# A change to a kernel

A Trainium2 kernel in Tile for eight cores. Each change is traced through the code before it is run; then its result is given, and at the end why.

## The inputs

From the reference program:

~~~python
D_MODEL = 1024
BATCH = 1
SEQ = 1024
DEPTH = 2
N_META = 16
GRID_W = 64
N_MIXERS = 3
RMS_EPS = 1e-6
NA_HEADS = 16
NA_HEAD_DIM = D_MODEL // NA_HEADS
WIN_H = 8
WIN_W = 16
COL_QBLOCK = WIN_W
COL_KBLOCK = 2 * WIN_W
GQA_Q_HEADS = 16
GQA_KV_HEADS = 4
GQA_HEAD_DIM = D_MODEL // GQA_Q_HEADS
Q_BLOCK = 128
ROPE_THETA = 10000.0
ML_HEADS = 4
ML_QK_DIM = D_MODEL // (2 * ML_HEADS)
ML_V_DIM = D_MODEL // ML_HEADS
ML_CHUNK = 64
FFN_RAW = -(-8 * D_MODEL // 3)
FFN_HIDDEN = -(-FFN_RAW // 256) * 256
kernel_name = 'hybrid_natten_gqa_mlstm_encoder'
_drawn_inputs = setup_float32
def setup_float32(seed: int = 0) -> dict:
    key = jax.random.key(0)
    ks = jax.random.split(key, 24)
    f32 = jnp.float32
    n_a = len(range(0, DEPTH, N_MIXERS))
    n_b = len(range(1, DEPTH, N_MIXERS))
    n_c = len(range(2, DEPTH, N_MIXERS))
    def w(k, shape, fan_in):
        return jax.random.normal(k, shape, f32) * (fan_in ** -0.5)
    def gain(k, shape):
        return 1.0 + 0.05 * jax.random.normal(k, shape, f32)
    gqa_cols = (GQA_Q_HEADS + 2 * GQA_KV_HEADS) * GQA_HEAD_DIM
    ml_cols = 2 * ML_HEADS * ML_QK_DIM + 2 * ML_HEADS * ML_V_DIM + 4 * ML_HEADS
    ib = 0.1 * jax.random.normal(ks[15], (n_c, 2, ML_HEADS), f32)
    fb = jnp.linspace(3.0, 6.0, ML_HEADS, dtype=f32) + 0.1 * jax.random.normal(ks[16], (n_c, 2, ML_HEADS), f32)
    c_gate_bias = jnp.stack([ib[:, 0], fb[:, 0], ib[:, 1], fb[:, 1]], axis=1)
    return {
        'x': jax.random.normal(ks[0], (BATCH, SEQ, D_MODEL), f32),
        'meta_tokens': jax.random.normal(ks[1], (N_META, D_MODEL), f32),
        'norm_mix': gain(ks[2], (DEPTH, D_MODEL)),
        'norm_ffn': gain(ks[3], (DEPTH, D_MODEL)),
        'norm_final': gain(ks[4], (D_MODEL,)),
        'a_w_qkv': w(ks[5], (n_a, D_MODEL, 3 * D_MODEL), D_MODEL),
        'a_rel_bias': 0.5 * jax.random.normal(ks[6], (n_a, NA_HEADS, 2 * WIN_H - 1, 2 * WIN_W - 1), f32),
        'a_meta_bias': 0.1 * jax.random.normal(ks[7], (n_a, NA_HEADS, N_META), f32),
        'a_w_o': w(ks[8], (n_a, D_MODEL, D_MODEL), D_MODEL),
        'b_w_qkv': w(ks[9], (n_b, D_MODEL, gqa_cols), D_MODEL),
        'b_q_norm': gain(ks[10], (n_b, GQA_HEAD_DIM)),
        'b_k_norm': gain(ks[11], (n_b, GQA_HEAD_DIM)),
        'b_w_o': w(ks[12], (n_b, D_MODEL, D_MODEL), D_MODEL),
        'c_w_in': w(ks[13], (n_c, D_MODEL, ml_cols), D_MODEL),
        'c_gate_bias': c_gate_bias,
        'c_out_norm': gain(ks[14], (n_c, ML_HEADS * ML_V_DIM)),
        'c_w_o': w(ks[17], (n_c, ML_HEADS * ML_V_DIM, D_MODEL), ML_HEADS * ML_V_DIM),
        'ffn_w1': w(ks[18], (DEPTH, D_MODEL, FFN_HIDDEN), D_MODEL),
        'ffn_w3': w(ks[19], (DEPTH, D_MODEL, FFN_HIDDEN), D_MODEL),
        'ffn_w2': w(ks[20], (DEPTH, FFN_HIDDEN, D_MODEL), FFN_HIDDEN),
    }
def setup_float32(seed=0):
    import zlib
    import numpy as np
    out = dict(_drawn_inputs(seed))
    spreads = {}
    factors = {'norm_mix': 3.271, 'a_meta_bias': 8.0, 'b_q_norm': 8.0, 'b_k_norm': 8.0}
    for name, (base, spread) in spreads.items():
        noise = np.random.default_rng([zlib.crc32(name.encode()), seed]).standard_normal(out[name].shape)
        drawn = base * np.exp(spread * noise) if base else spread * noise
        out[name] = __import__('jax').numpy.asarray(drawn.astype(out[name].dtype))
    for name, factor in factors.items():
        out[name] = (out[name] * factor).astype(out[name].dtype)
    return out
def setup_inputs():
    return {k: jnp.asarray(v).astype(jnp.bfloat16) for k, v in setup_float32(0).items()}
~~~

## The kernel

This version passes the check below. Parts that the changes do not touch are left out, as marked.

~~~python
import numpy as np
import ml_dtypes
import concourse.bass as bass
from concourse import mybir
from concourse.masks import make_identity
ALL = ("core_a", "core_b", "hbm")
BF, FH, F32 = mybir.dt.bfloat16, mybir.dt.float16, mybir.dt.float32
ACTF = mybir.ActivationFunctionType
ALU = mybir.AluOpType
AX = mybir.AxisListType
GROUPS = [list(range(8))]
EPS = 1e-6
NP = (64, 66)
# ... lines 14 to 16 left out
HT = (128, 128, 96)
# ... lines 18 to 26 left out
def _mask_table():
    out = np.zeros((128, 3, 736), np.float32)
    for v, (j, ks) in enumerate(((0, 0), (1, 8), (3, 32))):
        col = 0
        for half in range(2):
            nr, r0 = HALF_NR[half], HALF_R0[half]
            for g, i, xk in ((g, i, x) for g in range(4) for i in range(nr) for x in range(8)):
                    kr, kc = r0 + i, ks + 8 * g + xk
                    for p in range(128):
                        r, c = 8 * half + p // 16, 16 * j + p % 16
                        rs = min(max(r - 4, 0), 8)
                        qs = min(max(c - 8, 0), 48)
# ... lines 39 to 57 left out
def kernel(tc, ins, outs):
# ... lines 59 to 66 left out
    def after(later, earlier, info=SYNC):
# ... lines 68 to 75 left out
    ):
        nat_cm = tc.sbuf_pool(name="nat", bufs=1)
        nat = nat_cm.__enter__()
        def mm(dtype=F32, n=512):
            return pmm.tile([128, n], dtype, name="mm", tag="mm")
        def sa_(dtype=F32, n=512):
            return ps1.tile([128, n], dtype, name="s1", tag="s1")
        def sb_(dtype=F32, n=512):
            return ps2.tile([128, n], dtype, name="s2", tag="s2")
        turn = [0]
# ... lines 86 to 114 left out
        idb = per.tile([128, 128], BF, name="idb")
        nc.vector.tensor_copy(idb[:], idf[:])
        idh = per.tile([128, 128], FH, name="idh")
        nc.vector.tensor_copy(idh[:], idf[:])
        onesd = per.tile([128, 128], BF, name="onesd")
        nc.gpsimd.memset(onesd[:], 1.0 / 1024.0)
        epst = per.tile([128, 1], F32, name="epst")
# ... lines 122 to 125 left out
        hT = [per.tile([128, 8, n], F32, name=f"hT{p}") for p, n in enumerate(NP)]
        gT = per.tile([128, 40], F32, name="gT")
        xps = []
        for p in range(2):
            ps = pmm.tile([128, 512], BF, name="xps", tag="mm")
            for k in range(8):
                nc.tensor.transpose(ps[:, 64 * k:64 * k + 64], xt[p][:, k * 128:(k + 1) * 128], idb[0:64, 0:64])
            xps.append(ps)
        mps = ps1.tile([128, 64], BF, name="mps", tag="s1")
        nc.tensor.transpose(mps[:, 16:56], gn[:], idb[0:40, 0:40])
        for k in range(8):
            nc.tensor.transpose(mps[:, 2 * k:2 * k + 2], mt[0:2, k * 128:(k + 1) * 128], idb[0:2, 0:2])
        xv = [ps[:].rearrange("p (k t) -> p k t", k=8) for ps in xps]
        for ks in (slice(0, 4), slice(4, 8)):
            nc.vector.tensor_copy(hT[0][:, ks, :], xv[0][:, ks, :])
        nc.vector.tensor_copy(gT[:], mps[:, 16:56])
# ... lines 142 to 171 stand in the diff
            for _ in range(reps):
                nc.tensor.matmul(ps[:, 0:cols], lhsT=idb[:], rhs=rhs, start=True, stop=True)
# ... lines 174 to 187 stand in the diff
                                 start=k == 0, stop=k == 7)
            return ps[0:m, 0:4 * n].rearrange("d (r t) -> d r t", t=n)
        def residual(norm, g, terms):
            p, n = norm.p, norm.n
            ps = acc()
            for m in range(4):
                tl = terms(4 * g + m)
# ... lines 195 to 201 stand in the diff
            for _ in gen:
                pass
        def out_terms(w, ain):
            return lambda m: [(w[:, k, 128 * m:128 * m + 128], ain[:, k, :]) for k in range(8)]
# ... lines 206 to 219 stand in the diff
                return e
            def send(self, cc, sem, p, part):
                sl, mp = ((slice(0, 2), 128), (slice(2, 3), 96))[part]
                ga, gt = self.ga[p][0:mp, sl], self.gt[p][0:mp, sl]
                inc = cc.remote_dma_broadcast_einops(ga, gt, remote_sem=sem, rearrange="R p a S t -> S p a R t")
# ... lines 225 to 231 stand in the diff
                        load(e)
                    if t >= 1 and rh == 1:
# ... lines 234 to 251 stand in the diff
            r = residual(n1, 0, t1)
            next(r)
            n0.rstd()
            between(0, n0)
            run(r)
            run(residual(n1, 1, t1))
            n1.rstd()
            between(1, n1)
            behind()
        def gated(gate, out, in_):
            d = nc.sync.dma_start(out=out, in_=in_)
            if gate is not None:
                after(d, gate)
            return d
        def up_loads(i):
            w1 = per.tile([128, 8, 352], BF, name=f"w1_{i}", tag="w1")
            w3 = per.tile([128, 8, 352], BF, name=f"w3_{i}", tag="w3")
            return (w1, w3), [(w1[:], ins["ffn_w1"][i].rearrange("(k p) f -> p k f", p=128)),
                              (w3[:], ins["ffn_w3"][i].rearrange("(k p) f -> p k f", p=128))]
        def wo_loads(name, src):
            w = per.tile([128, 8, 1024], BF, name=name, tag="wo")
            sv = src[0].rearrange("(k p) f -> p k f", p=128)
            return w, [(w[:, k:k + 4], sv[:, k:k + 4]) for k in range(0, 8, 4)]
        def down_loads(i):
            w2 = per.tile([128, 3, 8, 1024], BF, name=f"w2_{i}", tag="w2")
            src = ins["ffn_w2"][i].rearrange("(r z) f -> z r f", z=352)
            return w2, [(w2[0:HT[t], t, r:r + 4], src[128 * t:128 * t + HT[t], r:r + 4]) for t in range(3) for r in (0, 4)]
        uall = new_uall()
        tflip = nat.tile([46, 63], BF, name="tflip")
        nc.gpsimd.tensor_scalar(tflip[:], tpad[:, ::-1], -1.0, 0.0, op0=ALU.mult, op1=ALU.add)
        nc.sync.dma_start(out=tpad_dram[:, :, :].rearrange("h r c -> (h r) c"), in_=tflip[:])
        with tc.collective(replica_groups=GROUPS, shared_outs=[uall[:]], sems=2) as cc:
            norms = [Norm(p, 0) for p in range(2)]
            for p in range(2):
                for g in range(2):
                    norms[p].squares(g)
                if p == 0:
                    norms[0].rstd()
# ... lines 290 to 296 stand in the diff
        td = tpad_dram[:, :, :]
        for a in range(8):
            src = bass.AP(td.tensor, (7 - a) * 63, [[1, 16], [1449, 2], [1, 993]])
            nc.sync.dma_start(out=mexp[16 * a:16 * a + 16, :, :], in_=src)
        msk = nat.tile([128, 3, 736], BF, name="msk")
        nc.sync.dma_start(out=msk[:], in_=mask_dram[:, :, :])
        nmb = nat.tile([128, 2, 16], BF, name="nmb")
        nc.gpsimd.tensor_scalar(nmb[:], mbb[:], -1.0, 0.0, op0=ALU.mult, op1=ALU.add)
        bia = nat.tile([128, 2, 4, 768], BF, name="bia")
        def bias_tile(eng, half, j, h):
# ... lines 307 to 313 left out
            dst = bia[:, h, j, off:off + nr * 32].rearrange("p (g a b) -> p g a b", g=4, b=8)
# ... lines 315 to 330 left out
        for p in range(2):
            for s in (2, 1, 0):
                for rh in range(2):
                    ps = project(uall, lambda k: wa[:, k, s, :], 128, p, rh)
                    c0, m0 = 512 * p + 256 * rh, 1024 + 8 * rh
# ... lines 336 to 339 left out
                    elif s == 0:
                        for h in range(2):
                            d = slice(64 * h, 64 * h + 64)
                            qv = qz[d, h, 512 * p:512 * p + 512].rearrange("d (j r c) -> d r j c", j=4, c=16)[:, 4 * rh:4 * rh + 4]
                            sv = ps[d, :, 0:64].rearrange("d r (j c) -> d r j c", c=16)
# ... lines 345 to 350 left out
                    else:
                        for half in range(2):
# ... lines 353 to 356 left out
                            q0, i0, cnt = rows[0][0], rows[0][1], len(rows)
                            dv = vT[half][:, :, i0:i0 + cnt, :].rearrange("d g r c -> d r g c")
                            sv = ps[:, q0:q0 + cnt, 0:64].rearrange("d r (g c) -> d r g c", c=8)
# ... lines 360 to 366 left out
        wo0, loads = wo_loads("wo_0", ins["a_w_o"])
# ... lines 368 to 370 left out
        w2, w2_loads = down_loads(0)
# ... lines 372 to 374 left out
        def v_chunks(half, jj):
            vf = vT[half][:].rearrange("d g r c -> d (g r c)")
            vps = sb_(FH, 1024)
            for j in (jj, jj + 1):
                base = KS[j] // 8 * HALF_NR[half] * 8
                for c, (c0, c1) in enumerate(chunks[half]):
                    o = (3 * (j - jj) + c) * 128
                    nc.tensor.transpose(vps[0:c1 - c0, o:o + 128], vf[:, base + c0:base + c1], idh[:])
                if half == 0:
                    o = (3 * (j - jj) + 2) * 128
                    nc.tensor.transpose(vps[96:112, o:o + 128], vTm[:], idh[:])
            vv = vps[:, 0:768].rearrange("p (j c d) -> p j c d", c=3, d=128)
            if half == 0:
                nc.vector.tensor_copy(vch[:, 0, jj:jj + 2, 0:2, :], vv[:, :, 0:2, :])
                nc.scalar.copy(vch[0:112, 0, jj:jj + 2, 2, :], vv[0:112, :, 2, :])
            else:
                nc.vector.tensor_copy(vch[:, 1, jj:jj + 2].rearrange("p j c d -> p (j c d)"), vps[:, 0:768])
        def v_meta():
            vps = sb_(FH, 1024)
# ... lines 394 to 409 stand in the diff
            if half == 2:
                nc.tensor.matmul(ps[0:16, 0:16], lhsT=qz[:, h, 1024:1040], rhs=kT[:, 1024:1040], start=True, stop=True)
                np_, n, bias = 16, 16, nmb[0:16, h, :]
            else:
                nr, r0 = HALF_NR[half], HALF_R0[half]
                np_, n = 128, nr * 32 + 16
                lq = qz[:, h, 512 * half + 128 * j:512 * half + 128 * j + 128]
                nc.tensor.matmul(ps[:, 0:nr * 32], lhsT=lq, rhs=kgrid[:, KS[j] // 8:KS[j] // 8 + 4, r0:r0 + nr, :], start=True, stop=True)
                nc.tensor.matmul(ps[:, nr * 32:n], lhsT=lq, rhs=kT[:, 1024:1040], start=True, stop=True)
                bias = bia[:, h, j, 368 * half:368 * half + n]
            z = nat.tile([128, 400], F32, name="z", bufs=3)
# ... lines 421 to 429 stand in the diff
            nc.vector.reciprocal(mx[0:np_, 3:4], mx[0:np_, 2:3])
            nc.gpsimd.tensor_scalar(pt[0:np_, 0:n], pt[0:np_, 0:n], mx[0:np_, 3:4], 0.0, op0=ALU.mult, op1=ALU.add)
        def key_chunks(half):
            return {0: ((0, 128), (128, 256), (256, 368)), 1: ((0, 128), (128, 256), (256, 384), (384, 400)), 2: ((0, 16),)}[half]
        def t_flip(i):
            half, j, h = tiles[i]
            pt, np_, n = pts.pop(i)
            pc = key_chunks(half)
            pps = sb_(FH, 1024)
            psb = nat.tile([128, 4, 128], FH, name="psb", bufs=3)
            psbs[i] = psb
            for c, (c0, c1) in enumerate(pc):
                nc.tensor.transpose(pps[0:c1 - c0, 128 * c:128 * c + np_], pt[0:np_, c0:c1], idh[0:np_, 0:np_])
            if half == 2:
                nc.vector.tensor_copy(psb[0:16, 0, 0:16], pps[0:16, 0:16])
                return
            lastn = pc[-1][1] - pc[-1][0]
            nf = len(pc) - 1
            nc.vector.tensor_copy(psb[:, 0:nf, :].rearrange("p a b -> p (a b)"), pps[:, 0:128 * nf])
            nc.scalar.copy(psb[0:lastn, nf, :], pps[0:lastn, 128 * nf:128 * nf + 128])
        def t_values(i):
# ... lines 451 to 457 left out
            nq = 16 if half == 2 else 128
# ... lines 459 to 462 left out
            if h == 1:
                if half == 2:
                    nc.scalar.copy(ao[1][:, :, 64:66], op[:, 0:16].rearrange("p (s t) -> p s t", t=2))
                else:
                    nc.scalar.copy(ao[half][:, :, 16 * j:16 * j + 16], op[:, 0:128].rearrange("p (s c) -> p s c", c=16))
        uall = new_uall()
        wb = per.tile([128, 8, 256], BF, name="wb")
        bsrc = ins["b_w_qkv"][0].rearrange("(k p) c -> p k c", p=128)
        kvh = pid // 2
        qkn = per.tile([2, 64], BF, name="qkn")
        w2_loads += [
# ... lines 474 to 477 left out
            (qkn[1:2, :], ins["b_k_norm"][:, :]),
        ]
        def ffn_load(e, k=2):
            for _ in range(k):
# ... lines 482 to 508 stand in the diff
                    send_heads(cc, cc.sems[0], ain[0], ao[0])
                if i in (14, 15):
                    run(residual(nm[0], i - 14, out_terms(wo0, ain[0])))
# ... lines 512 to 518 stand in the diff
                    gated(e, *w2_loads.pop(0))
            send_heads(cc, cc.sems[2], ain[1], ao[1])
            f = finish_mixer(cc, uall, up0, nm[1], wo0, ain[1])
        nat_cm.__exit__(None, None, None)
        gqa_cm = tc.sbuf_pool(name="gqa", bufs=1, reuse_waits="tile")
        gq_ = gqa_cm.__enter__()
        rope = gq_.tile([128, 2, 1040], F32, name="rope")
        w2_loads.append((rope[0:64], rope_dram[:, :, :]))
        ffn_rest(f, 3, ffn_load)
        assert not w2_loads
        wo1, loads = wo_loads("wo_1", ins["b_w_o"])
        up1, l2 = up_loads(1)
        late = loads + l2
        blk = gq_.tile([128, 128], BF, name="blk")
# ... lines 533 to 539 stand in the diff
        vaug = gq_.tile([128, 9, 128], FH, name="vaug")
        nc.gpsimd.memset(vaug[:, :, 64:128], 1.0)
        vT2 = gq_.tile([128, 1040], FH, name="vT2")
        qkT = sb_(BF, 512)
        nc.tensor.transpose(qkT[0:64, 0:2], qkn[0:2, :], idb[0:2, 0:2])
        gq = per.tile([128, 2], F32, name="gq")
        for half in range(2):
            d = slice(64 * half, 64 * half + 64)
            nc.vector.tensor_scalar(gq[d, 0:1], qkT[0:64, 0:1], 0.125, None, op0=ALU.mult)
            nc.vector.tensor_copy(gq[d, 1:2], qkT[0:64, 1:2])
        perm = gq_.tile([128, 128], FH, name="perm")
        pv, iv = (t[:].rearrange("p (g s c) -> p g s c", s=2, c=16) for t in (perm, idh))
        for b in range(2):
            nc.vector.tensor_copy(pv[:, :, b, :], iv[:, :, 1 - b, :])
        ropek = gq_.tile([64, 2, 1040], F32, name="ropek")
# ... lines 555 to 559 left out
        class Unit:
            def __init__(self, q, p, rh):
                self.q, self.p, self.rh, self.n = q, p, rh, NP[p]
                self.m = 128 if q else 64
                self.c0, self.w = 512 * p + 4 * rh * NP[p], 4 * NP[p]
            def project(self, uall):
                n, m, w = self.n, self.m, self.w
                cols = slice(0, 128) if self.q else slice(128, 256)
                self.ps = project(uall, lambda k: wb[:, k, cols], 128, self.p, self.rh).rearrange("d r t -> d (r t)")
                self.sq = wk.tile([128, 264], BF, name="rsq", bufs=2)
                self.gate = nc.scalar.activation(self.sq[0:m, 0:w], self.ps[0:m], ACTF.Square)
                tab = (rope if self.q else ropek)[0:m, :, self.c0:self.c0 + w]
                self.ab = gq_.tile([128, 2, 264], FH, name="rab", bufs=3)
                nc.vector.tensor_tensor(self.ab[0:m, :, 0:w], self.ps[0:m].unsqueeze(1).to_broadcast([m, 2, w]), tab, op=ALU.mult)
            def turn(self):
                m, w = self.m, self.w
                ss = sb_()
                nc.tensor.matmul(ss[0:m, 0:w], lhsT=blk[0:m, 0:m], rhs=self.sq[0:m, 0:w], start=True, stop=True)
                rl = gq_.tile([128, 264], F32, name="rrl", bufs=1)
                nc.scalar.activation(rl[0:m, 0:w], ss[0:m, 0:w], ACTF.Ln, bias=epst[0:m])
                self.rs = gq_.tile([128, 264], F32, name="rrs", bufs=2)
                nc.scalar.activation(self.rs[0:m, 0:w], rl[0:m, 0:w], ACTF.Exp, scale=-0.5)
                if not self.q:
                    nc.scalar.copy(vT2[64:128, self.c0:self.c0 + w], self.ps[64:128])
                self.rot = acc()
                nc.tensor.matmul(self.rot[0:m, 0:w], lhsT=idh[0:m, 0:m], rhs=self.ab[0:m, 0, 0:w], start=True, stop=False)
                nc.tensor.matmul(self.rot[0:m, 0:w], lhsT=perm[0:m, 0:m], rhs=self.ab[0:m, 1, 0:w], start=False, stop=True)
            def place(self):
                n, w = self.n, self.w
                if not self.q:
                    nc.vector.tensor_tensor(ka[0:64, self.c0:self.c0 + w], self.rot[0:64, 0:w], self.rs[0:64, 0:w], op=ALU.mult)
                    return
                rv, sv = (t[:, 0:w].rearrange("d (r t) -> d r t", t=n) for t in (self.rot, self.rs))
                for h in range(2):
# ... lines 594 to 694 stand in the diff
                warm(acc, 1)
            units[i - 1].turn()
            if i >= 2:
                units[i - 2].place()
            if i == 3:
                warm(acc, 6)
        units[4].place()
        units[5].turn()
        warm(acc, 2)
        vps = sb_(FH, 1024)
# ... lines 705 to 743 stand in the diff
        ffn_rest(f, 3)
        every = per.tile([64, 2, 2, 8, 512], BF, name="every", tag="uall")
# ... lines 746 to 765 stand in the diff
~~~

## The check

Each version is built for the chip and then run in the instruction-level simulator with its race detector on. The run must end, and the outputs must be finite and agree with the reference within bounds. A version can fail by a data race, a semaphore race, a deadlock, NaN or inf, wrong values, a read of memory that it has not written, or a refusal by the build. The simulator fills memory that was never written with NaN and refuses most reads of bytes that still belong to an earlier tile. Tile gives a tile its slot at its first write; tiles of one tag take their slots in the order in which the code first writes them, while other ready work may be reordered; a deadlock over slots is found when the kernel is built.

## Change 1, to the kernel above

~~~diff
--- before.py
+++ after.py
@@ -142,30 +142,51 @@
         nc.vector.tensor_copy(hT[1][:, :, 64:66], mps[:, 0:16].rearrange("p (k t) -> p k t", k=8))
         for ks in (slice(0, 4), slice(4, 8)):
             nc.vector.tensor_copy(hT[1][:, ks, 0:64], xv[1][:, ks, :])
+        def vol(shape, size, name):
+            t = wk.tile([128, size], FH, name=name, bufs=1)
+            n = int(np.prod(shape))
+            dims = " ".join("abc"[:len(shape)])
+            return t[:, 0:n].rearrange(f"p ({dims}) -> p {dims}", **dict(zip("abc", shape)))
         class Norm:
-            def __init__(self, p, gcol):
-                self.p, self.n, self.gcol = p, NP[p], gcol
-                self.sq = wk.tile([128, 8, self.n], BF, name=f"sq{p}", bufs=1)
-                self.hg = wk.tile([128, 8, self.n], F32, name=f"hg{p}", bufs=1)
+            def __init__(self, p, gcol, n=None):
+                self.p, self.n, self.gcol = p, n or NP[p], gcol
+                self.sq = wk.tile([128, 8, NP[p]], BF, name=f"sq{p}", bufs=1)[:, :, 0:self.n]
+                self.hg = wk.tile([128, 8, NP[p]], F32, name=f"hg{p}", bufs=1)[:, :, 0:self.n]
             def squares(self, g):
                 ks = slice(4 * g, 4 * g + 4)
-                nc.scalar.activation(self.sq[:, ks, :], hT[self.p][:, ks, :], ACTF.Square)
+                nc.scalar.activation(self.sq[:, ks, :], hT[self.p][:, ks, 0:self.n], ACTF.Square)
                 gv = gT[:, self.gcol + 4 * g:self.gcol + 4 * g + 4].unsqueeze(2).to_broadcast([128, 4, self.n])
-                nc.gpsimd.tensor_tensor(self.hg[:, ks, :], hT[self.p][:, ks, :], gv, op=ALU.mult)
+                nc.gpsimd.tensor_tensor(self.hg[:, ks, :], hT[self.p][:, ks, 0:self.n], gv, op=ALU.mult)
             def rstd(self):
                 n = self.n
                 ss = mm()
                 for k in range(8):
                     nc.tensor.matmul(ss[:, 0:n], lhsT=onesd[:], rhs=self.sq[:, k, :], start=k == 0, stop=k == 7)
-                lg = wk.tile([128, n], F32, name=f"lg{self.p}", bufs=1)
-                nc.scalar.activation(lg[:], ss[:, 0:n], ACTF.Ln, bias=epst[:])
-                nc.scalar.activation(ss[:, 128:128 + n], lg[:], ACTF.Exp, scale=-0.5)
+                lg = wk.tile([128, NP[self.p]], F32, name=f"lg{self.p}", bufs=1)[:, 0:n]
+                nc.scalar.activation(lg, ss[:, 0:n], ACTF.Ln, bias=epst[:])
+                nc.scalar.activation(ss[:, 128:128 + n], lg, ACTF.Exp, scale=-0.5)
                 self.rs = ss[:, 128:128 + n]
-            def result(self, dtype, name, cols=None):
-                w = cols or self.n
-                u = wk.tile([128, 8, w], dtype, name=f"{name}{self.p}", bufs=1)
-                self.last = nc.vector.tensor_tensor(u[:], self.hg[:, :, 0:w], self.rs[:, 0:w].unsqueeze(1).to_broadcast([128, 8, w]), op=ALU.mult)
+            def result(self):
+                u = vol([8, self.n], 8 * NP[self.p], f"u{self.p}")
+                self.last = nc.vector.tensor_tensor(u, self.hg, self.rs.unsqueeze(1).to_broadcast([128, 8, self.n]), op=ALU.mult)
                 return u
+        class FinalNorm(Norm):
+            def __init__(self, p, gcol, n):
+                super().__init__(p, gcol, n)
+                self.hgb = vol([8, n], 8 * NP[p], f"u{p}").bitcast(BF)
+            def squares(self, g):
+                ks = slice(4 * g, 4 * g + 4)
+                nc.scalar.activation(self.sq[:, ks, :], hT[self.p][:, ks, 0:self.n], ACTF.Square)
+                gv = gT[:, self.gcol + 4 * g:self.gcol + 4 * g + 4].unsqueeze(2).to_broadcast([128, 4, self.n])
+                nc.gpsimd.tensor_tensor(self.hgb[:, ks, :], hT[self.p][:, ks, 0:self.n], gv, op=ALU.mult)
+            def rstd(self):
+                ss = mm()
+                for k in range(8):
+                    nc.tensor.matmul(ss[0:64, 0:1], lhsT=self.sq[:, k, :], rhs=onesd[:, 0:1], start=k == 0, stop=k == 7)
+                lg = wk.tile([64, 2], F32, name=f"lgt{self.p}", bufs=1)
+                nc.scalar.activation(lg[:, 0:1], ss[0:64, 0:1], ACTF.Ln, bias=epst[0:64])
+                nc.scalar.activation(lg[:, 1:2], lg[:, 0:1], ACTF.Exp, scale=-0.5)
+                self.rt = lg[:, 1:2]
         def warm(tile_of, reps, cols=512):
             ps = tile_of()
             rhs = idb[:].unsqueeze(1).to_broadcast([128, cols // 128, 128])
@@ -174,14 +195,14 @@
         def new_uall():
             return per.tile([128, 2, 8, 8, 66], FH, name="uall", tag="uall")
         def send_u(cc, sem, uall, p, u):
-            dst = uall[:, p, :, :, 0:NP[p]]
-            inc = cc.remote_dma_broadcast_einops(dst, u[:], remote_sem=sem, repeat="R p k t -> S p R k t")
+            dst = uall[:, p, :, :, 0:u.shape[2]]
+            inc = cc.remote_dma_broadcast_einops(dst, u, remote_sem=sem, repeat="R p k t -> S p R k t")
             cc.wait_inc(sem, inc, acquire=[dst])
         def send_heads(cc, sem, ain, ao):
-            inc = cc.remote_dma_broadcast_einops(ain[:], ao[:], remote_sem=sem, rearrange="R p S t -> S p R t")
-            cc.wait_inc(sem, inc, acquire=[ain[:]])
-        def project(uall, lhs, m, p, rh):
-            n = NP[p]
+            inc = cc.remote_dma_broadcast_einops(ain, ao, remote_sem=sem, rearrange="R p S t -> S p R t")
+            cc.wait_inc(sem, inc, acquire=[ain])
+        def project(uall, lhs, m, p, rh, n=None):
+            n = n or NP[p]
             ps = acc()
             for k in range(8):
                 nc.tensor.matmul(ps[0:m, 0:4 * n], lhsT=lhs(k), rhs=uall[:, p, 4 * rh:4 * rh + 4, k, 0:n],
@@ -195,7 +216,7 @@
                 for i, (l, r) in enumerate(tl):
                     nc.tensor.matmul(ps[:, n * m:n * m + n], lhsT=l, rhs=r, start=i == 0, stop=i == len(tl) - 1)
                 yield
-            hv = hT[p][:, 4 * g:4 * g + 4, :]
+            hv = hT[p][:, 4 * g:4 * g + 4, 0:n]
             nc.vector.tensor_tensor(hv, ps[:, 0:4 * n].rearrange("p (m t) -> p m t", t=n), hv, op=ALU.add)
             norm.squares(g)
         def run(gen):
@@ -206,14 +227,13 @@
         def down_terms(w2, ga):
             return lambda m: [(w2[0:HT[t], t, r, 128 * m:128 * m + 128], ga[0:HT[t], t, r, :]) for t in range(3) for r in range(8)]
         class Ffn:
-            def __init__(self, uall, w1, w3):
-                self.uall, self.w1, self.w3 = uall, w1, w3
-                self.gt = [wk.tile([128, 3, 8, n], FH, name=f"gt{p}", bufs=1) for p, n in enumerate(NP)]
-                self.ga = [wk.tile([128, 3, 8, n], FH, name=f"ga{p}", bufs=1) for p, n in enumerate(NP)]
+            def __init__(self, uall, w1, w3, sizes):
+                self.uall, self.w1, self.w3, self.sizes = uall, w1, w3, sizes
+                self.gt, self.ga = ([vol([3, 8, n], 24 * NP[p], f"{g}{p}") for p, n in enumerate(sizes)] for g in ("gt", "ga"))
             def group(self, p, t, rh):
-                m, n = HT[t], NP[p]
-                a = project(self.uall, lambda k: self.w1[:, k, 128 * t:128 * t + m], m, p, rh)
-                b = project(self.uall, lambda k: self.w3[:, k, 128 * t:128 * t + m], m, p, rh)
+                m, n = HT[t], self.sizes[p]
+                a = project(self.uall, lambda k: self.w1[:, k, 128 * t:128 * t + m], m, p, rh, n)
+                b = project(self.uall, lambda k: self.w3[:, k, 128 * t:128 * t + m], m, p, rh, n)
                 s = wk.tile([128, 4, 66], F32, name="silu", bufs=2)
                 e = nc.scalar.activation(s[0:m, :, 0:n], a, ACTF.Silu)
                 nc.vector.tensor_tensor(self.gt[p][0:m, t, 4 * rh:4 * rh + 4, :], b, s[0:m, :, 0:n], op=ALU.mult)
@@ -225,7 +245,7 @@
                 cc.wait_inc(sem, inc, acquire=[ga])
         def ffn_rest(f, first, load=None):
             groups = [(p, t, rh) for p in range(2) for t in range(3) for rh in range(2)][first:]
-            with tc.collective(replica_groups=GROUPS, shared_outs=[g[:] for g in f.ga], sems=4) as cc:
+            with tc.collective(replica_groups=GROUPS, shared_outs=f.ga, sems=4) as cc:
                 for p, t, rh in groups:
                     e = f.group(p, t, rh)
                     if load:
@@ -234,18 +254,18 @@
                         f.send(cc, cc.sems[2 * p + t - 1], p, t - 1)
             nc.scalar.preload_act_table_set("natural_log_exp_and_others")
         def finish_mixer(cc, uall, up, norm, wo, ain1):
-            f = Ffn(uall, *up)
+            f = Ffn(uall, *up, (NP[0], norm.n))
             f.group(0, 0, 0)
+            f.group(0, 0, 1)
             for g in range(2):
                 run(residual(norm, g, out_terms(wo, ain1)))
-            f.group(0, 0, 1)
             nc.scalar.preload_act_table_set("natural_log_exp_and_others")
             norm.rstd()
             f.group(0, 1, 0)
-            send_u(cc, cc.sems[3], uall, 1, norm.result(FH, "u"))
+            send_u(cc, cc.sems[3], uall, 1, norm.result())
             return f
-        def down(f, w2, gcol, between, behind):
-            n0, n1 = Norm(0, gcol), Norm(1, gcol)
+        def down(f, w2, gcol, between, behind, kind=Norm):
+            n0, n1 = (kind(p, gcol, f.sizes[p]) for p in range(2))
             t0, t1 = down_terms(w2, f.ga[0]), down_terms(w2, f.ga[1])
             run(residual(n0, 0, t0))
             run(residual(n0, 1, t0))
@@ -290,7 +310,7 @@
             norms[1].rstd()
             warm(sb_, 9)
             for p in range(2):
-                u = norms[p].result(FH, "u")
+                u = norms[p].result()
                 send_u(cc, cc.sems[p], uall, p, u)
         after(load_wa(0), norms[0].last)
         mexp = nat.tile([128, 2, 993], BF, name="mexp")
@@ -394,16 +414,16 @@
             nc.tensor.transpose(vps[0:16, 0:128], vTm[:], idh[:])
             nc.scalar.copy(vm[:], vps[0:16, 0:128])
         kgrid = kT[:, 0:1024].rearrange("d (r g c) -> d g r c", g=8, c=8)
-        def new_ao(p):
-            return wk.tile([128, 8, NP[p]], FH, name=f"ao{p}", bufs=1)
-        def new_ain(p):
-            return wk.tile([128, 8, NP[p]], FH, name=f"ain{p}", bufs=1)
+        def new_ao(p, n=None):
+            return vol([8, n or NP[p]], 8 * NP[p], f"ao{p}")
+        def new_ain(p, n=None):
+            return vol([8, n or NP[p]], 8 * NP[p], f"ain{p}")
         ao = [new_ao(p) for p in range(2)]
         ain = [new_ain(p) for p in range(2)]
         tiles = [(0, j, h) for j in range(4) for h in range(2)] + [(1, j, h) for j in range(4) for h in range(2)]
         tiles.insert(9, (2, 0, 0))
         tiles.insert(12, (2, 0, 1))
-        ops, pts, mxs_, psbs = {}, {}, {}, {}
+        ops, pts, mxs_, psbs, zs = {}, {}, {}, {}, {}
         def t_scores(i):
             half, j, h = tiles[i]
             ps = sa_()
@@ -421,9 +441,11 @@
             mx = nat.tile([128, 4], F32, name="mx", bufs=6)
             pt = nat.tile([128, 400], FH, name="pt", bufs=6)
             nc.vector.tensor_tensor_reduce(z[0:np_, 0:n], ps[0:np_, 0:n], bias, 1.0, 3.0e38, ALU.add, ALU.min, mx[0:np_, 0:1])
-            e = nc.scalar.activation(pt[0:np_, 0:n], z[0:np_, 0:n], ACTF.Exp, bias=mx[0:np_, 0:1], scale=-1.0, accum_out=mx[0:np_, 2:3])
-            pts[i], mxs_[i] = (pt, np_, n), mx
-            return e
+            pts[i], mxs_[i], zs[i] = (pt, np_, n), mx, z
+        def t_exp(i):
+            pt, np_, n = pts[i]
+            mx = mxs_[i]
+            return nc.scalar.activation(pt[0:np_, 0:n], zs.pop(i)[0:np_, 0:n], ACTF.Exp, bias=mx[0:np_, 0:1], scale=-1.0, accum_out=mx[0:np_, 2:3])
         def t_scale(i):
             pt, np_, n = pts[i]
             mx = mxs_.pop(i)
@@ -482,27 +504,25 @@
                 if w2_loads:
                     o, s_ = w2_loads.pop(0)
                     gated(e, o, s_)
-        with tc.collective(replica_groups=GROUPS, shared_outs=[ain[0][:], ain[1][:], uall[:]], sems=4) as cc:
+        with tc.collective(replica_groups=GROUPS, shared_outs=[ain[0], ain[1], uall[:]], sems=4) as cc:
             nm = [Norm(p, 16) for p in range(2)]
-            v_chunks(0, 0)
-            v_chunks(0, 2)
             T = len(tiles)
             for i in range(T + 4):
                 if i < T:
-                    e = t_scores(i)
-                    if i in (0, 2):
-                        o, s_ = w2_loads.pop(0)
-                        gated(e, o, s_)
-                if i < T:
-                    warm(mm, 1, 512 if i < 4 else 256)
+                    t_scores(i)
+                    warm(mm, 1, 256)
                 if 1 <= i <= T:
                     t_scale(i - 1)
-                if i in (1, 2):
-                    v_chunks(1, 2 * i - 2)
+                if 0 <= i - 3 < T:
+                    t_flip(i - 3)
+                if i < T:
+                    e = t_exp(i)
+                    if i in (0, 2):
+                        gated(e, *w2_loads.pop(0))
+                if i < 4:
+                    v_chunks(i // 2, i % 2 * 2)
                 if i == 3:
                     v_meta()
-                if 0 <= i - 3 < T:
-                    t_flip(i - 3)
                 if i >= 4:
                     t_values(i - 4)
                 if i == 11:
@@ -512,7 +532,7 @@
                 if i == 16:
                     nm[0].rstd()
                 if i == 17:
-                    send_u(cc, cc.sems[1], uall, 0, nm[0].result(FH, "u"))
+                    send_u(cc, cc.sems[1], uall, 0, nm[0].result())
                 if i >= T:
                     warm(sa_, 1)
                 if i in (13, 14):
@@ -533,7 +553,7 @@
         nc.gpsimd.memset(blk[:], 0.0)
         nc.gpsimd.memset(blk[0:64, 0:64], 1.0 / 64.0)
         nc.gpsimd.memset(blk[64:128, 64:128], 1.0 / 64.0)
-        qa = gq_.tile([128, 2080], FH, name="qa")
+        qa = gq_.tile([128, 2048], FH, name="qa")
         ka = gq_.tile([128, 1040], FH, name="ka")
         nc.gpsimd.memset(qa[64:128, :], 0.0)
         nc.gpsimd.memset(ka[64:128, :], 1.0)
@@ -594,101 +614,70 @@
                     d = slice(64 * h, 64 * h + 64)
                     g0 = 1024 * h + 512 * self.p + 256 * self.rh
                     nc.vector.tensor_tensor(qa[0:64, g0:g0 + 256].rearrange("d (r c) -> d r c", c=64), rv[d, :, 0:64], sv[d, :, 0:64], op=ALU.mult)
-                    if self.p == 1:
-                        m0 = 2048 + 16 * h + 8 * self.rh
-                        nc.vector.tensor_tensor(qa[0:64, m0:m0 + 8].rearrange("d (r c) -> d r c", c=2), rv[d, :, 64:66], sv[d, :, 64:66], op=ALU.mult)
         units = [Unit(q, p, rh) for p in range(2) for q in (False, True) for rh in range(2)]
         uall = new_uall()
         with tc.collective(replica_groups=GROUPS, shared_outs=[uall[:]], sems=2) as cc:
             def hand(p, norm):
-                send_u(cc, cc.sems[p], uall, p, norm.result(FH, "u"))
+                send_u(cc, cc.sems[p], uall, p, norm.result())
             def first_units():
                 units[0].project(uall)
             down(f, w2, 8, hand, first_units)
         w2, w2_loads = down_loads(1)
-        ao = [new_ao(p) for p in range(2)]
-        ain = [new_ain(p) for p in range(2)]
-        mxs = gq_.tile([128, 17, 4], F32, name="mxs")
-        hl = gq_.tile([128, 17, 2], FH, name="hl")
-        CHUNKS = {"A": (0, 256), "B": (256, 256), "C": (1024, 512), "D": (512, 512), "E": (1536, 512), "M": (2048, 32)}
-        def piece(qt, b):
-            pn = 128 if qt < 16 else 32
+        ao = [new_ao(p, 64) for p in range(2)]
+        ain = [new_ain(p, 64) for p in range(2)]
+        mxs = gq_.tile([128, 16, 4], F32, name="mxs")
+        hl = gq_.tile([128, 16, 2], FH, name="hl")
+        CHUNKS = {"A": (0, 256), "B": (256, 256), "C": (1024, 512), "D": (512, 512), "E": (1536, 512)}
+        def scores(qt, b):
             s1 = sa_()
-            nc.tensor.matmul(s1[0:pn, :], lhsT=qa[:, 128 * qt:128 * qt + pn], rhs=ka[:, 512 * b:512 * b + 512], start=True, stop=True)
-            nc.vector.tensor_reduce(mxs[0:pn, qt, b:b + 1], s1[0:pn, :], axis=AX.X, op=ALU.max)
-        def qtiles(c):
+            nc.tensor.matmul(s1[:], lhsT=qa[:, 128 * qt:128 * qt + 128], rhs=ka[:, 512 * b:512 * b + 512], start=True, stop=True)
+            return s1
+        def half_max(qt, b):
+            s1 = scores(qt, b)
+            nc.vector.tensor_reduce(mxs[:, qt, b:b + 1], s1[:], axis=AX.X, op=ALU.max)
+        def finish_max(c):
             q0, w = CHUNKS[c]
-            return q0 // 128, max(w // 128, 1), min(w, 128)
-        def pieces(c):
-            t0, nq, _ = qtiles(c)
-            return [lambda i=i, b=b: piece(t0 + i, b) for i in range(nq) for b in range(2)]
-        def finish_max(c):
-            t0, nq, pn = qtiles(c)
+            t0, nq = q0 // 128, w // 128
             sm = mm()
             for i in range(nq):
-                nc.tensor.matmul(sm[0:pn, 16 * i:16 * i + 16], lhsT=qa[:, 128 * (t0 + i):128 * (t0 + i) + pn], rhs=ka[:, 1024:1040], start=True, stop=True)
+                nc.tensor.matmul(sm[:, 16 * i:16 * i + 16], lhsT=qa[:, 128 * (t0 + i):128 * (t0 + i) + 128], rhs=ka[:, 1024:1040], start=True, stop=True)
             qs = slice(t0, t0 + nq)
-            nc.vector.tensor_reduce(mxs[0:pn, qs, 2], sm[0:pn, 0:16 * nq].rearrange("p (a b) -> p a b", b=16), axis=AX.X, op=ALU.max)
-            nc.vector.tensor_reduce(mxs[0:pn, qs, 3], mxs[0:pn, qs, 0:3], axis=AX.X, op=ALU.max)
-            nc.vector.tensor_copy(hl[0:pn, qs, 0], mxs[0:pn, qs, 3])
-            nc.vector.tensor_tensor(hl[0:pn, qs, 1], mxs[0:pn, qs, 3], hl[0:pn, qs, 0], op=ALU.subtract)
+            nc.vector.tensor_reduce(mxs[:, qs, 2], sm[:, 0:16 * nq].rearrange("p (a b) -> p a b", b=16), axis=AX.X, op=ALU.max)
+            nc.vector.tensor_reduce(mxs[:, qs, 3], mxs[:, qs, 0:3], axis=AX.X, op=ALU.max)
+            nc.vector.tensor_copy(hl[:, qs, 0], mxs[:, qs, 3])
+            nc.vector.tensor_tensor(hl[:, qs, 1], mxs[:, qs, 3], hl[:, qs, 0], op=ALU.subtract)
         def spread_max(c):
-            t0, nq, pn = qtiles(c)
             q0, w = CHUNKS[c]
             mr = mm()
-            for i in range(nq):
-                nc.tensor.matmul(mr[64:66, 128 * i:128 * i + pn], lhsT=hl[0:pn, t0 + i, :], rhs=idh[0:pn, 0:pn], start=True, stop=True)
+            for i in range(w // 128):
+                nc.tensor.matmul(mr[64:66, 128 * i:128 * i + 128], lhsT=hl[:, q0 // 128 + i, :], rhs=idh[:], start=True, stop=True)
             nc.scalar.mul(qa[64:66, q0:q0 + w], mr[64:66, 0:w], -1.0)
         def divide(c, op):
             q0, w = CHUNKS[c]
-            rd = gq_.tile([64, 512], F32, name="rd", bufs=2)
+            rd = gq_.tile([64, 512], F32, name="rd")
             nc.scalar.activation(rd[:, 0:w], op[64:128, 0:w], ACTF.Ln)
             nc.scalar.activation(rd[:, 0:w], rd[:, 0:w], ACTF.Exp, scale=-1.0)
-            if c == "M":
-                for h in range(2):
-                    nc.vector.tensor_tensor(ao[1][64 * h:64 * h + 64, :, 64:66], op[0:64, 16 * h:16 * h + 16].rearrange("p (s t) -> p s t", t=2),
-                                            rd[:, 16 * h:16 * h + 16].rearrange("p (s t) -> p s t", t=2), op=ALU.mult)
-                return
             h, p, s0 = q0 // 1024, q0 % 1024 // 512, q0 % 512 // 64
             nc.vector.tensor_tensor(ao[p][64 * h:64 * h + 64, s0:s0 + w // 64, 0:64], op[0:64, 0:w].rearrange("p (s t) -> p s t", t=64),
                                     rd[:, 0:w].rearrange("p (s t) -> p s t", t=64), op=ALU.mult)
-        def values(op, pT, kt, w):
+        live = {}
+        def weigh(c, kt):
+            q0, w = CHUNKS[c]
             kn = 128 if kt < 8 else 16
-            nc.tensor.matmul(op[:, 0:w], lhsT=vaug[0:kn, kt, :], rhs=pT[0:kn, kt, 0:w], start=kt == 0, stop=kt == 8)
-        def attend(c, side):
+            if kt == 0:
+                live[c] = gq_.tile([128, 9, 512], FH, name="pT", bufs=2)
+            s2 = sb_()
+            nc.tensor.matmul(s2[0:kn, 0:w], lhsT=ka[:, 128 * kt:128 * kt + kn], rhs=qa[:, q0:q0 + w], start=True, stop=True)
+            return nc.scalar.activation(live[c][0:kn, kt, 0:w], s2[0:kn, 0:w], ACTF.Exp)
+        def values(c, kt):
             q0, w = CHUNKS[c]
-            op = mm()
-            pT = gq_.tile([128, 9, 512], FH, name="pT", bufs=2)
-            for kt in range(9):
-                kn = 128 if kt < 8 else 16
-                s2 = sb_()
-                nc.tensor.matmul(s2[0:kn, 0:w], lhsT=ka[:, 128 * kt:128 * kt + kn], rhs=qa[:, q0:q0 + w], start=True, stop=True)
-                e = nc.scalar.activation(pT[0:kn, kt, 0:w], s2[0:kn, 0:w], ACTF.Exp)
-                for fn in side.get(kt, ()):
-                    fn()
-                if kt in side.get("loads", ()) and w2_loads:
-                    gated(e, *w2_loads.pop(0))
-                if kt >= 2:
-                    values(op, pT, kt - 2, w)
-            values(op, pT, 7, w)
-            values(op, pT, 8, w)
-            divide(c, op)
-        def attend_meta():
-            q0, w = CHUNKS["M"]
-            op = mm()
-            pT = gq_.tile([128, 9, 32], FH, name="pTm")
-            s2 = sb_()
-            for kt in range(9):
-                kn = 128 if kt < 8 else 16
-                nc.tensor.matmul(s2[0:kn, w * kt:w * kt + w], lhsT=ka[:, 128 * kt:128 * kt + kn], rhs=qa[:, q0:q0 + w], start=True, stop=True)
-            nc.scalar.activation(pT[:, 0:8, :], s2[:, 0:8 * w].rearrange("p (a b) -> p a b", b=w), ACTF.Exp)
-            nc.scalar.activation(pT[0:16, 8, :], s2[0:16, 8 * w:9 * w], ACTF.Exp)
-            return op, pT
-        def end_meta(st):
-            op, pT = st
-            for kt in range(9):
-                values(op, pT, kt, 32)
-            divide("M", op)
+            kn = 128 if kt < 8 else 16
+            if kt == 0:
+                live[c, "op"] = mm()
+            op = live[c, "op"]
+            nc.tensor.matmul(op[:, 0:w], lhsT=vaug[0:kn, kt, :], rhs=live[c][0:kn, kt, 0:w], start=kt == 0, stop=kt == 8)
+            if kt == 8:
+                divide(c, op)
         for i in range(1, 6):
             units[i].project(uall)
             if i < 4:
@@ -705,39 +694,64 @@
         for kt in range(9):
             kn = 128 if kt < 8 else 16
             nc.tensor.transpose(vps[0:kn, 64 * kt:64 * kt + 64], vT2[64:128, 128 * kt:128 * kt + kn], idh[64:128, 64:128])
-        nc.scalar.copy(vaug[:, 0:8, 0:64], vps[:, 0:512].rearrange("p (g d) -> p g d", d=64))
-        nc.scalar.copy(vaug[0:16, 8, 0:64], vps[0:16, 512:576])
         units[5].place()
         for o, s_ in late:
             gated(units[5].gate, o, s_)
-        for fn in pieces("A"):
-            fn()
-            warm(mm, 1)
+        queue = [(qt, b) for qt in (0, 1, 2, 3, 8, 9, 10, 11, 4, 5, 6, 7, 12, 13, 14, 15) for b in range(2)]
+        def step(n=1):
+            for _ in range(n):
+                half_max(*queue.pop(0))
+        step(2)
+        warm(mm, 1)
+        nc.scalar.copy(vaug[:, 0:8, 0:64], vps[:, 0:512].rearrange("p (g d) -> p g d", d=64))
+        step(1)
+        warm(mm, 2)
+        nc.scalar.copy(vaug[0:16, 8, 0:64], vps[0:16, 512:576])
+        step(1)
+        warm(mm, 2)
         finish_max("A")
-        pB, pC, pD, pE, pM = (pieces(c) for c in "BCDEM")
-        pB[0]()
-        warm(mm, 1)
-        pB[1]()
+        step(2)
         spread_max("A")
         uall2 = new_uall()
-        with tc.collective(replica_groups=GROUPS, shared_outs=[ain[0][:], ain[1][:], uall2[:]], sems=4) as cc:
-            nm = [Norm(p, 24) for p in range(2)]
+        with tc.collective(replica_groups=GROUPS, shared_outs=[ain[0], ain[1], uall2[:]], sems=4) as cc:
+            nm = [Norm(p, 24, 64) for p in range(2)]
             u6, u7 = units[6], units[7]
-            attend("A", {0: [pB[2]], 1: [pB[3]], 2: [lambda: u6.project(uall)], 3: [lambda: finish_max("B")], 4: [u6.turn],
-                         5: [lambda: spread_max("B"), pC[0]], 6: [u6.place], 7: [pC[1]], 8: [lambda: u7.project(uall)]})
-            attend("B", {0: [pC[2]], 1: [u7.turn, pC[3]], 2: [pC[4]], 3: [u7.place], 4: [pC[5]], 5: [pC[6]], 6: [pC[7]],
-                         7: [lambda: finish_max("C")], 8: [pD[0], lambda: spread_max("C")]})
-            attend("C", {0: [pD[1]], 1: [pD[2]], 2: [pD[3]], 3: [pD[4]], 4: [pD[5]], 5: [pD[6]], 6: [pD[7]],
-                         7: [lambda: finish_max("D")], 8: [pE[0], lambda: spread_max("D")], "loads": (0, 4)})
-            send_heads(cc, cc.sems[0], ain[0], ao[0])
             ot = out_terms(wo1, ain[0])
-            meta = []
-            attend("D", {0: [pE[1]], 1: [pE[2]], 2: [pE[3]], 3: [pE[4]], 4: [pE[5]], 5: [pE[6], lambda: run(residual(nm[0], 0, ot))],
-                         6: [pE[7]], 7: [lambda: finish_max("E"), lambda: run(residual(nm[0], 1, ot))],
-                         8: [pM[0], lambda: spread_max("E")], "loads": (0, 6)})
-            attend("E", {0: [pM[1], nm[0].rstd], 1: [lambda: send_u(cc, cc.sems[1], uall2, 0, nm[0].result(FH, "u"))],
-                         2: [lambda: finish_max("M")], 3: [lambda: spread_max("M")], 5: [lambda: meta.append(attend_meta())],
-                         7: [lambda: end_meta(meta[0])], "loads": (3, 6)})
+            jobs = {
+                ("A", 3): [lambda: finish_max("B")],
+                ("A", 5): [lambda: spread_max("B")],
+                ("B", 1): [lambda: u6.project(uall)],
+                ("B", 3): [u6.turn],
+                ("B", 6): [u6.place],
+                ("B", 7): [lambda: finish_max("C")],
+                ("B", 8): [lambda: spread_max("C")],
+                ("C", 0): [lambda: u7.project(uall)],
+                ("C", 2): [u7.turn],
+                ("C", 4): [u7.place],
+                ("C", 7): [lambda: finish_max("D")],
+                ("C", 8): [lambda: spread_max("D")],
+                ("D", 1): [lambda: send_heads(cc, cc.sems[0], ain[0], ao[0])],
+                ("D", 6): [lambda: run(residual(nm[0], 0, ot))],
+                ("D", 7): [lambda: finish_max("E")],
+                ("D", 8): [lambda: run(residual(nm[0], 1, ot)), lambda: spread_max("E")],
+                ("E", 1): [nm[0].rstd],
+                ("E", 2): [lambda: send_u(cc, cc.sems[1], uall2, 0, nm[0].result())],
+            }
+            maxes = {"A": (0, 1, 2, 4, 6, 8), "B": (0, 2, 4, 5), "C": (0, 1, 2, 3, 5, 5, 6, 6), "D": (0, 1, 2, 3, 4, 5, 5, 6)}
+            for c, kts in maxes.items():
+                for kt in kts:
+                    jobs.setdefault((c, kt), []).insert(0, step)
+            steps = [(c, kt) for c in "ABCDE" for kt in range(9)]
+            loads_at = {("C", 0), ("C", 4), ("D", 0), ("D", 7), ("E", 3), ("E", 6)}
+            for i in range(len(steps) + 2):
+                if i < len(steps):
+                    e = weigh(*steps[i])
+                    if steps[i] in loads_at:
+                        gated(e, *w2_loads.pop(0))
+                if i >= 2:
+                    values(*steps[i - 2])
+                for fn in jobs.get(steps[i], ()) if i < len(steps) else ():
+                    fn()
             send_heads(cc, cc.sems[2], ain[1], ao[1])
             f = finish_mixer(cc, uall2, up1, nm[1], wo1, ain[1])
         gqa_cm.__exit__(None, None, None)
@@ -746,20 +760,19 @@
         ov = outs[0][0].rearrange("(q r p) f -> q p r f", q=2, p=64)
         with tc.collective(replica_groups=GROUPS, shared_outs=[every[:]], sems=4) as cc:
             def final(p, norm):
-                n = 64
                 for c in range(2):
-                    ks = slice(4 * c, 4 * c + 4)
-                    y = wk.tile([128, 4, n], BF, name=f"y{c}", bufs=2)
-                    nc.vector.tensor_tensor(y[:], norm.hg[:, ks, 0:n], norm.rs[:, 0:n].unsqueeze(1).to_broadcast([128, 4, n]), op=ALU.mult)
                     yps = sb_(BF, 1024)
                     for k in range(4):
-                        nc.tensor.transpose(yps[0:64, 128 * k:128 * k + 128], y[:, k, :], idb[:])
+                        nc.tensor.transpose(yps[0:64, 128 * k:128 * k + 128], norm.hgb[:, 4 * c + k, :], idb[:])
                     ysb = wk.tile([64, 512], BF, name=f"ysb{c}", bufs=2)
-                    nc.scalar.copy(ysb[:], yps[0:64, 0:512])
+                    if c == 0:
+                        nc.scalar.mul(ysb[:], yps[0:64, 0:512], norm.rt)
+                    else:
+                        nc.vector.tensor_scalar(ysb[:], yps[0:64, 0:512], norm.rt, None, op0=ALU.mult)
                     dst = every[:, p, c]
                     inc = cc.remote_dma_broadcast_einops(dst, ysb[:], remote_sem=cc.sems[2 * p + c], repeat="R p f -> S p R f")
                     cc.wait_inc(cc.sems[2 * p + c], inc, acquire=[dst])
-            down(f, w2, 32, final, lambda: None)
+            down(f, w2, 32, final, lambda: None, FinalNorm)
         for p in range(2):
             for c in range(2):
                 nc.sync.dma_start(out=ov[p][:, :, 512 * c:512 * c + 512], in_=every[:, p, c])
~~~

### Trace

1. Hunks in order.
 - `vol`: FH tiles in `wk`, tag by name, `bufs=1`, viewed as 2 or 3 dims.
 - `Norm`: optional width `n`; `sq`, `hg`, `lg` become sliced views; `result()` writes `u{p}`.
 - `FinalNorm`: BF product in `u{p}`; rstd as a [64,1] column, tile `lgt{p}`.
 - `send_u`, `send_heads`, `project`, `residual`: width taken from the argument.
 - `Ffn`: `sizes`; `gt`/`ga` through `vol`; `ffn_rest` passes `f.ga`.
 - `finish_mixer`: `f.group(0, 0, 1)` earlier. `down`: `kind`.
 - First mixer: `t_exp` split off, `v_chunks` inside the loop.
 - `qa` 2048 wide, meta queries dropped.
 - Second mixer: `attend` becomes `weigh`/`values` on one list of steps with `jobs`.
 - `final`: scale after the transpose.

2. `vol` shapes. `vol([8, 64], 8 * 66, "u1")` slices 512 of 528 columns and splits them as 8 x 64; `vol([3, 8, 66], 1584, "gt1")` uses all 1584. Does a narrower view leave unwritten bytes to be read? Readers go through the same view: `send_u` sends `u` whole, `dst = uall[:, p, :, :, 0:u.shape[2]]`. Dimensions are the receiver's too. No byte beyond the view is named.

3. Widths in layer 0. `Norm(p, 0)` and `Norm(p, 16)` have n = 64, 66. `finish_mixer` builds sizes `(NP[0], norm.n)` = (64, 66), and `down` makes norms from `f.sizes`, so `uall` for layer 1 holds all 66 columns that `units` project. Layer 1: `Norm(p, 24, 64)` gives sizes (64, 64). `send_u` in `finish_mixer` writes columns 0:64 of `uall2` half 1, and `project(..., n)` reads 0:64. `residual` reads `hT[p][..., 0:n]` against ps of 4·64 columns. Are the two meta tokens needed after layer 1's keys? Output `final` emits 64 tokens per p, and the residual and FFN work token by token. Not needed.

4. First mixer loop, T = 18, 22 trips. i=0: scores(0), `t_exp(0)`, load, `v_chunks(0,0)`. i=1: scores(1), `t_scale(0)`, `t_exp(1)`, `v_chunks(0,2)`. i=2: `v_chunks(1,0)`. i=3: `t_flip(0)`, `t_exp(3)`, `v_chunks(1,2)`, `v_meta`. i=4: first `t_values(0)`. So every `vch` part and `vm` is written before the first values. Names: `t_exp` reads `pts[i]` and `mxs_[i]` without popping; `t_scale(i-1)` pops `mxs_`, `t_flip(i-3)` pops `pts`. At i=9 that is exp 9, scale 8, flip 6, all alive. i=21: only `t_values(17)`. `z` has 3 slots, and each is consumed in its own trip; `pt` lives three trips out of 6 slots. `e` is set for i<18 and used at 13 and 14. The sb_ tiles of flip and chunks are each drained by copies that need nothing later, so no slot cycle forms.

5. `finish_mixer`: can `f.group(0, 0, 1)` read `uall` before it arrives? It reads p=0, the half that `f.group(0, 0, 0)` already reads, filled by the earlier `send_u(..., 0, ...)` with `cc.wait_inc`. Its `gt` slice 4:8 is separate. It closes.

6. Queue of maxima: 32 entries, tiles 0-3, 8-11, 4-7, 12-15, two each. Before the loop 2+1+1 steps give tiles 0 and 1, then `finish_max("A")`, then `step(2)` gives tile 2. A: six steps, tile 3 at kt 0 and 1, so `finish_max("B")` at A3 has tiles 2, 3; tiles 8, 9 follow. B: four steps, tiles 10, 11, the last at B5; `finish_max("C")` at B7. C: eight, tiles 4 to 7, the last at C6; finish D at C7. D: eight, tiles 12 to 15, the last at D6; finish E at D7. Sum 6+6+4+8+8 = 32; the list never underflows.

7. Do tiles read `qa` before `place` writes it? `u6.place` (B6) writes 512:768 and 1536:1792, that is tiles 4, 5, 12, 13; tile 4 is first read at C0. `u7.place` (C4) writes 768:1024 and 1792:2048; tile 6 is read at C5. Chunks A, B and C come from units 2 and 3, placed before. Rows 64:66 must be zero while maxima are taken: each `spread_max` follows its own `finish_max`. B is spread at A5, C at B8, D at C8, E at D8, each before that chunk's first `weigh`.

8. Value lag. `values(*steps[i - 2])` puts `values("C", 8)` at i=28, which is D1. Does `send_heads` of `ao[0]` at D1 precede C's `divide`? In one trip the order is weigh, values, then jobs, so `divide("C")` is traced first, and Tile orders the DMA behind it. A, B, C fill partitions 0:64 (slots 0:4, 4:8) and 64:128 (0:8) of `ao[0]`. D and E fill `ao[1]`; i runs to 46, so `values("E", 8)` precedes the last `send_heads`. For i of 45 and 46 the conditional yields `()`, so `steps[i]` is not indexed.

9. PSUM slots. `op` for c is written from (c,2) to (c+1,1), so the next op begins a trip later: one op at a time. `rot` of u6 lives B3 to B6, with only sa_ and sb_ tiles traced between; u7's lives C2 to C4. Does a later tile need to come before `place`? By data `place` depends on `rot` and `rs` only, and the tiles of the maxima traced before it are freed by their own reduces, so no cycle is seen. `ss` of `nm[0].rstd` at E1 lives to `result` at E2, next to one op. The pool counts are left out; no added long holder beyond those in the old schedule appears. `pT` with 2 slots: A's last read is at B1, C's first write at C0.

10. `vaug` copies are moved behind some maxima: `vps` holds one sb_ slot, and no sb_ tile is traced between. `values("A", 0)` comes after both. `loads_at` has six entries and `down_loads(1)` six loads.

11. Semaphores: 0, 1, 2 and 3 are used once each in both mixers; `uall2` first receives at E2, after `u7.project(uall)` at C0.

12. `FinalNorm`. Matmul: lhsT `sq[:, k, :]` [128,64], rhs `onesd[:, 0:1]`, out `ss[0:64, 0:1]`: mean square per token on partitions. `rt` is [64,1] fp32 at start partition 0, matching `yps[0:64]`. ScalarE's scale may be a per-partition pointer, and VectorE reads PSUM at any dtype, as the Trainium skill's pages on ScalarE and PSUM say; both write SBUF. Does `hgb` reuse `u{p}` while a send reads it? It is a new tile of the same tag, and its first write waits for the old release, whose readers end without it. `squares` on both groups writes all 8 k before `rstd` and the transposes. `hg` there is never written nor read. Rounding the unnormalised product to bf16 costs one bf16 rounding, as `y` did, and writing the scaled `ysb` costs another.

13. Space: `y0`, `y1`, `pTm` and one `rd` slot go, `lgt` adds 32 bytes each; net shrinkage.

14. Forecast: no fault found. The riskiest new access is the D1 send of `ao[0]`, closed by `values` running before `jobs` in the same trip. What remains uncertain is builder acceptance of `nc.scalar.mul` with a pointer and of `bitcast` on a view. A pass is expected.

Verdict before the run: it passes the check (chance of passing: 83 in 100).

### Result

The version passed the check.

## Why change 1 passed

A near version read memory that it had not written, or went out of bounds:

~~~text
concourse.bass_interp.WorkerFailure: Worker process crashed during simulation: 1 (exit code 1), 2 (exit code 1), 3 (exit code 1), 4 (exit code 1), 5 (exit code 1), 6 (exit code 1), 7 (exit code 1), 8 (exit code 1)
Worker 1 raised RuntimeError: Attempt to read data for sbuf tensor qa_1383 (id: 152) accessed memory that's potentially conflicting with
- qz_147 (line 123, id: 16)
(The other workers' errors are in this exception's `raised`, and on stderr.)
~~~

From that version to this one:

~~~diff
--- before.py
+++ after.py
@@ -738,5 +738,5 @@
                 ("E", 2): [lambda: send_u(cc, cc.sems[1], uall2, 0, nm[0].result())],
             }
-            maxes = {"A": (0, 1, 2, 4, 6, 8), "B": (0, 2, 4, 5), "C": (0, 1, 2, 3, 4, 5, 6, 6), "D": (0, 1, 2, 3, 4, 5, 5, 6)}
+            maxes = {"A": (0, 1, 2, 4, 6, 8), "B": (0, 2, 4, 5), "C": (0, 1, 2, 3, 5, 5, 6, 6), "D": (0, 1, 2, 3, 4, 5, 5, 6)}
             for c, kts in maxes.items():
                 for kt in kts:
~~~

The tightest place is `qa` in the second mixer. `memset(qa[64:128, :], 0.0)` fills only the upper rows; rows 0:64 come from `place`. `u7.place` writes columns 768:1024 and 1792:2048, which are query tiles 6, 7, 14 and 15. `half_max` reads a whole tile, `qa[:, 128 * qt:128 * qt + 128]`, through `scores`.

Jobs of one `(c, kt)` run in list order, and `insert(0, step)` puts a maximum ahead of the other jobs there. So a maximum of tile 6 at `("C", 4)` would be traced before `u7.place`, with no write of rows 0:64 to depend on. In the passing version, "C": `(0, 1, 2, 3, 5, 5, 6, 6)` takes tiles 4 and 5 at kt 0 to 3. It skips kt 4, takes tile 6 twice at kt 5, and tile 7 twice at kt 6.

The near version had `(0, 1, 2, 3, 4, 5, 6, 6)`. Its fifth C step, tile 6 with b = 0, fell at kt 4 and read columns 768:896 too early. The message names `qa_1383` conflicting with `qz_147`, bytes still counted as another tile's. It names no instruction. The one line that differs moves only this step, from kt 4 to kt 5, so the reader is the matmul of that `half_max`. The rule that most reads of bytes still belonging to an earlier tile are refused comes from the check's description, and the message shows such a refusal.

The trace in hindsight. The forecast was right. Step 7 decided it: `u7.place` at C4 writes 768:1024, "tile 6 is read at C5". Step 6 supplied the queue order behind that. Neither step notes that `insert(0, step)` runs a maximum before the job of the same kt, which makes C4 itself too early. Step 14 named the `ao[0]` send as the riskiest access, not this one.

Step 4 is false in "i=21: only `t_values(17)`": `if i >= T: warm(sa_, 1)` also runs on that trip, since T is 18. Nothing depended on it.

Step 9 rested on left-out pool counts. The pass settles the build's view of those slots, and step 14's doubts about `nc.scalar.mul` with a pointer and `bitcast` on a view. Chip behaviour is not run.

To carry over. When a change interleaves readers with producers through a job table, list per slot which columns each reader takes, and check the order inside one slot, here set by `insert(0, step)`, against the producer that first writes those columns.
